# A change to a kernel

A Trainium2 kernel in Tile for eight cores. Each change is traced through the code before it is run; then its result is given, and at the end why.

## The inputs

From the reference program:

~~~python
D_MODEL = 1024
BATCH = 1
SEQ = 1024
DEPTH = 1
DEC_BATCH = 1
DEC_SEQ = 256
PAST_LEN = 128
GRID_W = 64
N_HEADS_NA = 8
HEAD_DIM = 64
NA_WIDTH = N_HEADS_NA * HEAD_DIM
NA_KH = 8
NA_KW = 16
N_FOURIER_GROUPS = 4
FOURIER_GROUP_DIM = 128
FOURIER_WIDTH = N_FOURIER_GROUPS * FOURIER_GROUP_DIM
IN_WIDTH = 3 * NA_WIDTH + FOURIER_WIDTH + 2 * D_MODEL
SPLITS = (NA_WIDTH, 2 * NA_WIDTH, 3 * NA_WIDTH, 3 * NA_WIDTH + FOURIER_WIDTH,
          3 * NA_WIDTH + FOURIER_WIDTH + D_MODEL)
N_EXPERTS = 16
EXPERT_FF = 2048
EC_CAPACITY_FACTOR = 2
RMS_EPS = 1e-6
kernel_name = "hybrid_na_fnet_ec_encoder"
_drawn_inputs = setup_float32
def setup_float32(seed: int = 0) -> dict:
    key = jax.random.key(0)
    ks = jax.random.split(key, 16)
    f32 = jnp.float32
    nrm = lambda k, shape, s: jax.random.normal(k, shape, f32) * s
    return {
        "x_prompt": nrm(ks[0], (BATCH, SEQ, D_MODEL), 1.0),
        "x_sample": nrm(ks[1], (DEC_BATCH, DEC_SEQ, D_MODEL), 1.0),
        "norm1_g": 1.0 + nrm(ks[2], (DEPTH, D_MODEL), 0.02),
        "w_in": nrm(ks[3], (DEPTH, D_MODEL, IN_WIDTH), D_MODEL ** -0.5),
        "q_norm_g": 1.0 + nrm(ks[4], (DEPTH, HEAD_DIM), 0.02),
        "k_norm_g": 1.0 + nrm(ks[5], (DEPTH, HEAD_DIM), 0.02),
        "rpb": nrm(ks[6], (DEPTH, N_HEADS_NA, 2 * NA_KH - 1, 2 * NA_KW - 1), 0.5),
        "w_na_out": nrm(ks[7], (DEPTH, NA_WIDTH, D_MODEL), NA_WIDTH ** -0.5),
        "w_fourier": nrm(ks[8], (DEPTH, FOURIER_WIDTH, D_MODEL), FOURIER_WIDTH ** -0.5),
        "w_out": nrm(ks[9], (DEPTH, D_MODEL, D_MODEL), D_MODEL ** -0.5),
        "norm2_g": 1.0 + nrm(ks[10], (DEPTH, D_MODEL), 0.02),
        "w_router": nrm(ks[11], (DEPTH, D_MODEL, N_EXPERTS), D_MODEL ** -0.5),
        "w_gate_e": nrm(ks[12], (DEPTH, N_EXPERTS, D_MODEL, EXPERT_FF), D_MODEL ** -0.5),
        "w_up_e": nrm(ks[13], (DEPTH, N_EXPERTS, D_MODEL, EXPERT_FF), D_MODEL ** -0.5),
        "w_down_e": nrm(ks[14], (DEPTH, N_EXPERTS, EXPERT_FF, D_MODEL), EXPERT_FF ** -0.5),
    }
def setup_float32(seed=0):
    import zlib
    import numpy as np
    out = dict(_drawn_inputs(seed))
    spreads = {}
    factors = {'norm1_g': 4.265, 'q_norm_g': 7.334, 'k_norm_g': 8.0, 'norm2_g': 3.862}
    for name, (base, spread) in spreads.items():
        noise = np.random.default_rng([zlib.crc32(name.encode()), seed]).standard_normal(out[name].shape)
        drawn = base * np.exp(spread * noise) if base else spread * noise
        out[name] = __import__('jax').numpy.asarray(drawn.astype(out[name].dtype))
    for name, factor in factors.items():
        out[name] = (out[name] * factor).astype(out[name].dtype)
    return out
def setup_inputs():
    return {k: jnp.asarray(v).astype(jnp.bfloat16) for k, v in setup_float32(0).items()}
~~~

## The kernel

This version passes the check below. Parts that the changes do not touch are left out, as marked.

~~~python
import numpy as np
import ml_dtypes
import concourse.bass as bass
from concourse import mybir
from concourse.kernels.custom_comms.operand import get_peer_info
from concourse.libnrt import PhysicalAddress, logical_to_physical_core_id
A = mybir.AluOpType
F = mybir.ActivationFunctionType
X = mybir.AxisListType.X
F32 = mybir.dt.float32
F16 = mybir.dt.float16
BF = mybir.dt.bfloat16
# ... lines 13 to 15 left out
K = 1024
# ... lines 17 to 20 left out
def _consts():
# ... lines 22 to 29 left out
    for nm, v in (("coss", np.cos(th)), ("sins", np.sin(th))):
        hi = v.astype(np.float16)
        lo = (v - hi).astype(np.float16)
# ... lines 33 to 35 left out
    cd, sd = np.cos(th), np.sin(th)
    m = np.zeros((128, 2, 128))
    for h in range(2):
        m[0:64, h] = cd[h * 64:(h + 1) * 64]
        m[64:128, h] = -sd[h * 64:(h + 1) * 64]
    hi = m.astype(np.float16)
    c["cd"] = np.stack([hi, (m - hi).astype(np.float16)], 1).reshape(128, 512)
    c["id16"] = np.eye(128, dtype=np.float16)
    c["idf"] = np.eye(128, dtype=np.float32)
# ... lines 45 to 52 left out
    cc = np.arange(64)
    c0 = np.clip(cc - 8, 0, 48)
    col = (cc[None, :] >= c0[:, None]) & (cc[None, :] < c0[:, None] + 16)
    col = np.concatenate([col, col], 0)
    tm = np.where(col[:, None, :], 0.0, NEG) * np.ones((1, 16, 1))
    c["tmask"] = tm.reshape(128, 1024).astype(ml_dtypes.bfloat16)
# ... lines 59 to 62 left out
    c["imask"] = ti.reshape(128, 640).astype(ml_dtypes.bfloat16)
    sg = np.ones((128, 2), np.float32) / 32.0
    sg[64:128, 1] *= -1.0
    c["sgn"] = sg
    return c
def kernel(tc, ins, outs):
    nc = tc.nc
# ... lines 70 to 77 stand in the diff
    pid_p = P.partition_id()
    pool_cm = tc.sbuf_pool(name="main", bufs=1)
    pool = pool_cm.__enter__()
    def t(name, shape, dt, off):
        return pool.tile(shape, dt, name=name, tag=name, offset=int(off * K))
    CB = 203.5
    cbo = [0]
    def ct(name, shape, dt):
# ... lines 86 to 90 left out
        return pool.tile(shape, dt, name=name, tag=name, offset=int(CB * K) + o)
    id16 = ct("id16", [128, 128], F16)
    idb = ct("idb", [128, 128], BF)
    idf = ct("idf", [128, 128], F32)
    cdm = ct("cdm", [128, 2, 2, 128], F16)
    iot = ct("iot", [128, 128], F16)
    ss = ct("ss", [128, 10], F32)
    rstd = ct("rstd", [128, 10], F32)
    sso = ct("sso", [128, 2], F32)
    rso = ct("rso", [128, 2], F32)
    mhalf = ct("mhalf", [128, 32], F32)
    g1 = ct("g1", [128, 8], F32)
    g1b = ct("g1b", [128, 8], BF)
    ms = ct("ms", [128, 20], F32)
    rq = ct("rq", [128, 20], F32)
    st2 = ct("st2", [128, 2, 8], F32)
# ... lines 107 to 118 left out
    one16 = ct("one16", [128, 1], F16)
    onef = ct("onef", [128, 1], F32)
    sgn = ct("sgn", [128, 2], F32)
    man = tc.manual_schedule(engines={mybir.EngineType.SP, mybir.EngineType.PE, mybir.EngineType.DVE, mybir.EngineType.Activation})
    man.__enter__()
    xn = {i: t("xn%d" % i, [128, 1024], BF, 2 * i) for i in (8, 9)}
    xTs = t("xTs", [128, 8, 256], BF, 0)
    pay = t("pay", [128, 1024], BF, 4)
    xTp = t("xTp", [128, 8, 1024], BF, 72)
    rst8 = t("rst8", [128, 8, 1], F32, 178)
    xo = t("xo", [128, 1024], BF, 195.5)
    xs = t("xs", [32, 1024], BF, 197.5)
    wraw = t("wraw", [128, 8, 256], BF, 92)
    whi = t("whi", [128, 8, 256], F16, 96)
# ... lines 133 to 140 stand in the diff
    SY.dma_start(out=xn[8][:], in_=ins["x_sample"][0, 0:128, :])
    SY.dma_start(out=xn[9][:], in_=ins["x_sample"][0, 128:256, :])
# ... lines 143 to 158 stand in the diff
    V.memset(onef[:], 1.0)
# ... lines 160 to 166 stand in the diff
    coss = t("coss", [128, 2, 2, 256], F16, 173)
    sins = t("sins", [128, 2, 2, 256], F16, 175)
    P.iota(iot[:], [[1, 128]], base=0, channel_multiplier=0, allow_small_or_imprecise_dtypes=True)
    g2c = t("g2c", [128, 8], BF, 201.5)
# ... lines 171 to 176 stand in the diff
        if kind == "d":
            tl = t("w%d%s%d" % (e, kind, c), [128, 4, 1024], BF, off)
            SY.dma_start(out=tl[:], in_=wd[0, e, c * 512:(c + 1) * 512, :].rearrange("(i p) d -> p i d", p=128))
        else:
            src = wg if kind == "g" else wu
            tl = t("w%d%s%d" % (e, kind, c), [128, 8, 512], BF, off)
            SY.dma_start(out=tl[:], in_=src[0, e, :, c * 512:(c + 1) * 512].rearrange("(k p) f -> p k f", p=128))
        W[e, kind, c] = tl
    def gate(n, ap):
        SY.dma_start(out=gated[n:n + 1, 0:ap.shape[-1]], in_=ap)
    ps_cm = tc.psum_pool(name="ps1", bufs=1)
    pp = ps_cm.__enter__()
    def ps(shape, dt=F32):
        return pp.tile(shape, dt, name="ps", tag="ps", bufs=4)
    sqj = t("sqj", [128, 1024], BF, 70)
# ... lines 192 to 196 left out
    sq = t("sq", [128, 10, 2, 64], F32, 126)
# ... lines 198 to 200 left out
    kk = t("kk", [128, 10, 4, 64], F16, 141)
    QT = t("QT", [128, 1280], F16, 146)
    KH = t("KH", [128, 1280], F16, 148.5)
    KL = t("KL", [128, 1280], F16, 151)
# ... lines 205 to 215 stand in the diff
        pz = ps([128, 256])
        nl = 128 if i < 8 else 256
        for k in range(8):
            lt = xTp[:, i, k * 128:(k + 1) * 128] if i < 8 else xTs[:, k, (i - 8) * 128:(i - 7) * 128]
            T.matmul(pz[:], lt, whi[:, k, 0:256], start=(k == 0), stop=False, skip_group_check=True)
# ... lines 221 to 227 stand in the diff
        pv = pz[:, 128:192].unsqueeze(1).to_broadcast([128, 2, 64])
        V.tensor_scalar(vv[:, i], pv, rs(i), None, A.mult)
        if i >= 8:
            V.scalar_tensor_tensor(vvl[:, i - 8], pv, rs(i), vv[:, i], A.mult, A.subtract)
            V.scalar_tensor_tensor(ffl[:, i - 8, :], pz[:, 192:256], rs(i), ff[:, i, :], A.mult, A.subtract)
# ... lines 233 to 241 stand in the diff
        n = b - a
        zf = zqk[:, a:b].rearrange("p t h d -> p (t h) d")
        qnf = qn[:, a:b].rearrange("p t h d -> p (t h) d")
        V.tensor_tensor(qnf, zf, rq[:, 2 * a:2 * b].unsqueeze(2).to_broadcast([128, 2 * n, 64]), A.mult)
        V.tensor_copy(kk[:, a:b, 0:2, :], qn[:, a:b, 1, :].unsqueeze(2).to_broadcast([128, n, 2, 64]))
        P.tensor_tensor(tq[:, a:b], qn[:, a:b, 0, :], ggb[:].unsqueeze(1).to_broadcast([128, n, 64]), A.mult)
        V.tensor_tensor(kk[:, a:b, 2, :], qn[:, a:b, 1, :], kk[:, a:b, 1, :], A.subtract)
# ... lines 249 to 255 stand in the diff
    xgt = t("xgt", [128, 8, 32], F32, 110)
    xg = t("xg", [128, 8, 192], F16, 116)
    def own_norm():
# ... lines 259 to 282 stand in the diff
        V.tensor_tensor(xgt[:], pxs[:], g1[:].unsqueeze(2).to_broadcast([128, 8, 32]), A.mult)
        V.tensor_copy(xg[:, :, 128:160], xgt[:])
        V.tensor_tensor(xg[:, :, 160:192], xgt[:], xg[:, :, 128:160], A.subtract)
    def qkT(a, b):
        for n, (src, dst) in enumerate(((lambda i: qq[:, i, :], QT),
                                        (lambda i: kk[:, i, 0:2, :], KH),
                                        (lambda i: kk[:, i, 2:4, :], KL))):
            pt = ps([128, b - a, 128], F16)
            for i in range(a, b):
                s_ = src(i)
                if n:
                    s_ = s_.rearrange("p a b -> p (a b)")
                T.transpose(pt[:, i - a, :], s_, id16[:])
            o_ = dst[:, a * 128:b * 128].rearrange("p (t c) -> p t c", c=128)
            if n < 2 or a == 0:
                S.activation(o_, pt[:], F.Copy)
            else:
                V.tensor_copy(o_, pt[:])
    S.activation(gsl[:, 0:1], onef[:], F.Exp)
    S.activation(sqj[:], xo[:], F.Square, accum_out=sso[:, 0:1])
    pto = ps([128, 8, 128], BF)
# ... lines 304 to 343 stand in the diff
        if n in (2, 4, 6, 8):
# ... lines 345 to 355 stand in the diff
            qknorm(6, 8)
            qknorm2(4, 6)
    wgf = t("wgf", [128, 8, 1024], BF, 0)
    wga = t("wga", [128, 8, 1024], BF, 72)
    for tl, c in ((wgf, 3072), (wga, 2048)):
        for h in range(2):
            SY.dma_start(out=tl[:, 4 * h:4 * h + 4], in_=w_in[0, h * 512:(h + 1) * 512, c:c + 1024].rearrange("(k p) c -> p k c", p=128))
    wna = t("wna", [128, 8, 1024], BF, 28)
    wf = t("wf", [128, 4, 1024], BF, 20)
    wo = t("wo", [128, 8, 1024], BF, 44)
    SY.dma_start(out=g2c[:], in_=ins["norm2_g"][0, :].rearrange("(k p) -> p k", p=128))
    SY.dma_start(out=wrb[:], in_=ins["w_router"][0].rearrange("(k p) e -> p k e", p=128))
    SY.dma_start(out=cdm[:], in_=cd["cd"][:, :].rearrange("p (l h c) -> p l h c", l=2, h=2))
    snd1 = t("snd1", [128, 8, 192], F16, 184)
# ... lines 370 to 372 left out
    def exchange(*xs_):
        with tc.collective(replica_groups=G8, shared_outs=[o for o, _, _ in xs_], sems=1) as cc:
            inc = 0
            for o, i, kw in xs_:
                inc += cc.remote_dma_broadcast_einops(o, i, remote_sem=cc.sems[0], **kw)
            cc.wait_inc(cc.sems[0], inc, acquire=[o for o, _, _ in xs_])
# ... lines 379 to 385 left out
    def four_a(q):
        pf = ps([128, 2, 192])
# ... lines 388 to 392 left out
        sl = slice(2 * q, 2 * q + 2)
# ... lines 394 to 398 left out
    def four_b(a):
        po = ps([128, 2, 192])
# ... lines 401 to 408 left out
    def gpair(n):
        g, w = (1, wgf) if n < 4 else (0, wga)
        a = 2 * (n % 4)
        po = ps([128, 2, 192])
# ... lines 413 to 420 left out
    def scores(b):
        if b < 8:
            if 2 <= b <= 5:
                k0, nk, bias, nv = (b - 2) * 128, 640, Tint[:, 0:10, :], 576
            else:
                j0 = {0: 7, 1: 5, 6: 3, 7: 1}[b]
                k0, nk, bias, nv = (0 if b < 2 else 512), 512, Tm[:, j0:j0 + 8, :], 512
        else:
            j0 = 7 if b == 8 else 5
            k0, nk, bias, nv = 1024, 256, Tm[:, j0:j0 + 4, :], 256
        bias = bias.rearrange("p a b -> p (a b)")
        sc = pp.tile([128, 640], F32, name="sc", tag="sc", bufs=2)
        for (o, w) in ((0, min(nk, 512)), (512, nk - 512)):
            if w <= 0:
                continue
            q_ = QT[:, b * 128:(b + 1) * 128]
            T.matmul(sc[:, o:o + w], idb[:], bias[:, o:o + w], start=True, stop=False)
            T.matmul(sc[:, o:o + w], q_, KH[:, k0 + o:k0 + o + w], start=False, stop=False)
            T.matmul(sc[:, o:o + w], q_, KL[:, k0 + o:k0 + o + w], start=False, stop=True)
        return sc, nk, nv, k0 // 128
    def smax(b, st):
        sc, nk, nv, kt = st
        mo = 182.75 + (b % 3) / 32
        nmx = t("nmx%d" % b, [128, 2], F32, mo)
        V.tensor_reduce(nmx[:, 0:1], sc[:, 0:nv], X, A.max, negate=True)
        return nmx
    def sexp(b, st, nmx):
        sc, nk, nv, kt = st
        pr = t("pr%d" % b, [128, 640], F16, 96 + 1.25 * (b % 3))
        sm_ = t("sm%d" % b, [128, 2], F32, 182.75 + (b % 3) / 32 + 0.125)
        S.activation(pr[:, 0:nk], sc[:, 0:nk], F.Exp, bias=nmx[:, 0:1], scale=1.0, accum_out=sm_[:, 0:1])
        return pr, sm_
    def snorm(b, nk, pr, sm_):
# ... lines 454 to 461 stand in the diff
        ft = ff[:, k, :]
        for (h, tr) in ((0, cosp), (64, sinp)):
            T.matmul(pab[h:h + 64, 0:512], ft, tr[:, k, 0:512], start=(k == 0), stop=(k == 7))
            T.matmul(pab[h:h + 64, 512:513], ft, tr[:, k, 512:513], start=(k == 0), stop=(k == 7))
    pas = ps([128, 256])
    for k in range(2):
        fh, fl = ff[:, 8 + k, :], ffl[:, k, :]
        for (h, tr) in ((0, coss), (64, sins)):
# ... lines 470 to 485 stand in the diff
    gate(2, rc1[0:1, 0, 0:32])
    SY.dma_start(out=wf[:], in_=ins["w_fourier"][0].rearrange("(h p) d -> p h d", p=128))
    for h in range(2):
        SY.dma_start(out=wna[h * 64:(h + 1) * 64], in_=ins["w_na_out"][0].rearrange("(h p) d -> p h d", p=64))
    SY.dma_start(out=wo[:], in_=ins["w_out"][0].rearrange("(h p) d -> p h d", p=128))
# ... lines 491 to 494 left out
    for b in range(10):
        nk, kt = ST_[b][1], ST_[b][3]
        nt, pr = nk // 128, PR_[b][0]
        ptp = ps([128, 5, 128], F16)
        for j in range(nt):
            T.transpose(ptp[:, j, :], pr[:, j * 128:(j + 1) * 128], id16[:])
        pts = t("pts%d" % b, [128, 5, 128], F16, 99.75 + 1.25 * (b % 3))
        h = nt // 2
        V.tensor_copy(pts[:, 0:h], ptp[:, 0:h])
        S.activation(pts[:, h:nt], ptp[:, h:nt], F.Copy)
        if b + 1 < 10:
            snorm(b + 1, ST_[b + 1][1], *PR_[b + 1])
        if b + 2 < 10:
            ST_[b + 2] = scores(b + 2)
            nmx = smax(b + 2, ST_[b + 2])
        if b == 2:
            qkT(8, 10)
# ... lines 512 to 519 left out
        po = ps([128, 128])
        for j in range(nt):
            T.matmul(po[:], vv[:, kt + j].rearrange("p a b -> p (a b)"), pts[:, j, :], start=(j == 0), stop=(j == nt - 1 and b < 8))
        if b >= 8:
            for j in range(nt):
                T.matmul(po[:], vvl[:, j].rearrange("p a b -> p (a b)"), pts[:, j, :], start=False, stop=(j == nt - 1))
        if b < 8:
            d_, p_ = snd2[:, b, 0:128], po[:]
        else:
            d_, p_ = snd2[:, 4 * (b - 8):4 * (b - 8) + 4, 128:160], po[:].rearrange("p (s f) -> p s f", f=32)
        S.activation(d_, p_, F.Copy, scale=0.5)
        if b + 2 < 10:
            PR_[b + 2] = sexp(b + 2, ST_[b + 2], nmx)
        V.scalar_tensor_tensor(d_[64:128], p_[64:128], 0.5, d_[64:128], A.mult, A.subtract)
    exchange((rc2[:], snd2[:], A2A))
    four_b(6)
# ... lines 536 to 543 stand in the diff
    pp = ps_cm.__enter__()
    def ps(shape, dt=F32):
        return pp.tile(shape, dt, name="ps", tag="ps", bufs=5)
    BK = ((0, 3), (3, 6), (6, 8))
    mT = t("mT", [128, 8, 192], F16, 170)
    for (a, b) in BK:
        po = ps([128, 3, 160])
        for m in range(a, b):
            for k in range(8):
                T.matmul(po[:, m - a, :], wna[:, k, m * 128:(m + 1) * 128], rc2[:, k, :], start=(k == 0), stop=(k == 7))
        V.scalar_tensor_tensor(t1[:, a:b], th[:, 0, a:b], 1.0, po[:, 0:b - a], A.add, A.mult)
        V.tensor_tensor(mT[:, a:b, 0:160], t1[:, a:b], t2[:, a:b], A.add)
        V.tensor_tensor(msm[:, a:b], t1[:, a:b, 128:160], mT[:, a:b, 128:160], A.subtract)
        V.tensor_tensor(mT[:, a:b, 160:192], msm[:, a:b], t2[:, a:b, 128:160], A.add)
    x2T = t("x2T", [128, 8, 160], F32, 165)
    x2q = t("x2q", [128, 8, 160], F16, 115)
    selb = t("selb", [48, 2, 128], BF, 155.5)
    P.dma_start(out=selb[:], in_=cd["sel"][bass.ds(pid_p, 1), :, :].rearrange("o e (j m) -> (o e) j m", j=2))
    tie = t("tie", [128, 128], F32, 156)
    P.dma_start(out=tie[:], in_=cd["tie"][:, :])
# ... lines 564 to 617 stand in the diff
    V.tensor_tensor(ar[:], aff[:], a3[:, :, 0], A.subtract)
    V.tensor_copy(a3[:, :, 1], ar[:])
    V.tensor_tensor(a3[:, :, 2], ar[:], a3[:, :, 1], A.subtract)
    pat = ps([48, 160], BF)
    T.transpose(pat[:, 0:128], a3[:, 0].rearrange("p a b -> p (a b)"), idb[:])
    T.transpose(pat[:, 128:160], a3[0:32, 1].rearrange("p a b -> p (a b)"), idb[0:32, 0:32])
    affT = t("affT", [48, 160], BF, 177)
    S.activation(affT[:], pat[:], F.Copy)
# ... lines 626 to 648 stand in the diff
    abc = t("abc", [128, 2, 1024], F32, 138.5)
    abs_ = t("abs", [128, 2, 256], F32, 146.5)
    affs = t("affs", [48, 8, 32], BF, 180.5)
    pc = ps([128, 10, 2])
    for R in range(8):
        T.matmul(pc[:, R, :], affa[:, R, 0:128], selb[:, :, 0], start=True, stop=True)
    def abc_mm(j):
        for h in range(2):
            pb = ps([128, 4, 128])
# ... lines 658 to 662 left out
            else:
                S.activation(o_, pb[:], F.Copy)
    abc_mm(0)
    S.activation(affs[:], affa[:, :, 128:160], F.Copy)
# ... lines 667 to 669 left out
    def sample_cols():
        pq = ps([128, 2, 2])
        for q in range(2):
            T.matmul(pq[:, q, :], affs[:, 4 * q:4 * q + 4, :].rearrange("p a b -> p (a b)"), selb[:, :, 0], start=True, stop=True)
        pbs = ps([128, 2, 8, 32])
        for j in range(2):
            T.matmul(pbs[:, j], selb[:, j, :], affa[:, :, 128:160], start=True, stop=True)
        S.activation(abs_[:], pbs[:].rearrange("p j a b -> p j (a b)"), F.Copy)
        pcs = ps([32, 8, 2])
        for R in range(8):
            T.matmul(pcs[:, R, :], affa[:, R, 128:160], selb[:, :, 0], start=True, stop=True)
        S.activation(acols[:], pq[:], F.Copy)
        S.activation(gcols[:], pcs[:], F.Copy)
    def compare(cmp, row, acl, J, nb):
        lo, hi = J * 128, J * 128 + 128
        if J > 0:
            V.tensor_scalar(cmp[:, 0:lo], row[:, 0:lo], acl, None, A.is_lt)
        V.scalar_tensor_tensor(cmp[:, lo:hi], row[:, lo:hi], acl, tie[:], A.subtract, A.is_lt)
        if J < nb - 1:
# ... lines 689 to 691 left out
    def rank_cmp(j, J):
        n = ncmp[0]
        ncmp[0] += 1
        cmp = t("cmp%d_%d" % (j, J), [128, 1024], F16, (148.5, 150.5, 152.5, 136)[n % 4])
        lo, hi = J * 128, J * 128 + 128
        row, acl = abc[:, j, :], acol[:, J, j:j + 1]
        V.scalar_tensor_tensor(cmp[:, lo:hi], row[:, lo:hi], acl, tie[:], A.subtract, A.is_lt)
        if 4 <= J < 7:
            V.tensor_scalar(cmp[:, hi:1024], row[:, hi:1024], acl, 0.0, A.is_le, A.add, accum_out=rsm[:, j, J:J + 1])
        elif J < 4:
            V.tensor_scalar(cmp[:, hi:1024], row[:, hi:1024], acl, None, A.is_le)
            S.activation(junk[:, hi:1024], cmp[:, hi:1024], F.Copy, accum_out=rsm[:, j, J:J + 1])
        return cmp
    def rank_sum(prk, cmp, J):
        for I in range(J, 8):
            T.matmul(prk[:, I:I + 1], cmp[:, I * 128:(I + 1) * 128], one16[:], start=(J == 0 and I == 0), stop=(J == I),
                     skip_group_check=True)
# ... lines 709 to 714 left out
        return r
    prk0 = pp.tile([128, 8], F32, name="cb1", tag="cb1", bufs=1)
    for J in range(8):
# ... lines 718 to 736 stand in the diff
    STo = t("STo", [128, 2, 1024], BF, 178)
    SSo = t("SSo", [32, 2, 256], BF, 182)
    pgs = pp.tile([128, 4], F32, name="pgs", tag="cb0", bufs=1)
    def sum_sample(cs):
        prs = ps([32, 8])
        for q in range(2):
            for R in range(8):
                T.matmul(prs[:, R:R + 1], cs[q][:, R * 32:(R + 1) * 32], one16[:], start=(q == 0 and R == 0), stop=(q == 1),
                         skip_group_check=True)
# ... lines 746 to 750 left out
    def onehots(j, prk):
        V.tensor_tensor(rk[:, j], prk[:], rsm[:, j], A.subtract)
        V.tensor_tensor(rk[:, j], rk[:, j], rcst[:], A.add)
        for R in range(8):
            V.tensor_scalar(Sm[:, j, R, :], iot[:], rk[:, j, R:R + 1], None, A.is_equal)
    def gather_s(j):
        pgm = ps([128, 8, 32])
        for m in range(8):
            for R in range(8):
                T.matmul(pgm[:, m, :], h2sa[:, R, m * 128:(m + 1) * 128], Ss[:, j, R], start=(R == 0), stop=(R == 7))
        V.tensor_tensor(xe[:, :, j, 128:160], pgm[:], g2f[:].unsqueeze(2).to_broadcast([128, 8, 32]), A.mult)
    def gather(j, *hs):
        for h in hs:
            pg = ps([128, 4, 128])
            for R in range(8):
                for m in range(4):
                    T.matmul(pg[:, m, :], h2a[:, R, (4 * h + m) * 128:(4 * h + m + 1) * 128], Sm[:, j, R],
                             start=(R == 0 and m == 0), stop=(R == 7), skip_group_check=True)
            for m in range(4):
                o_, c_ = xe[:, 4 * h + m, j, 0:128], g2f[:, 4 * h + m:4 * h + m + 1]
                if m % 2 == 0:
                    V.tensor_scalar(o_, pg[:, m, :], c_, None, A.mult)
                else:
                    S.activation(o_, pg[:, m, :], F.Copy, scale=c_)
    def gate_slots(j):
        for R in range(8):
            T.matmul(pgs[:, j:j + 1], Sm[:, j, R, :], gcol[:, R, j:j + 1], start=(R == 0), stop=(R == 7))
        for R in range(8):
            T.matmul(pgs[0:32, 2 + j:3 + j], Ss[:, j, R, :], gcols[:, R, j:j + 1], start=(R == 0), stop=(R == 7))
        V.tensor_copy(gsl[:, j:j + 1], pgs[:, j:j + 1])
        V.tensor_copy(gsl[0:32, 2 + j:3 + j], pgs[0:32, 2 + j:3 + j])
    def slot_major(j):
        pst = ps([128, 8, 128], F16)
        pss = ps([32, 8, 32], F16)
        for R in range(8):
            T.transpose(pst[:, R, :], Sm[:, j, R, :], id16[:])
        for R in range(8):
            T.transpose(pss[:, R, :], Ss[:, j, R, :], id16[0:32, 0:32])
        V.tensor_copy(STo[:, j, :].rearrange("p (a b) -> p a b", b=128), pst[:])
# ... lines 790 to 806 stand in the diff
    yeT = t("yeT", [128, 8, 160], BF, 146)
    yal, yas = [], []
    aTs = [t("aT%d" % j, [128, 16, 160], BF, (165, 141)[j]) for j in range(2)]
    def up(j, i):
        c, o = i // 4, (i % 4) * 128
        pgu = ps([128, 2, 160])
        for n, kind in enumerate(("g", "u")):
            for k in range(8):
                T.matmul(pgu[:, n, :], W[j, kind, c][:, k, o:o + 128], xe[:, k, j, :], start=(k == 0), stop=(k == 7))
        sg = t("sg%d_%d" % (j, i), [128, 160], F32, 156.5 + 0.625 * (i % 2))
        S.activation(sg[:], pgu[:, 0, :], F.Silu)
        V.tensor_tensor(aTs[j][:, i, :], sg[:], pgu[:, 1, :], A.mult)
    def down(j):
        for (a, b) in BK:
            py = ps([128, 3, 160])
# ... lines 822 to 825 left out
            S.activation(yeT[:, a:b], py[:, 0:b - a], F.Copy)
    def emit(j):
        pt = ps([128, 8, 128], BF)
        pts_ = ps([32, 8, 128], BF)
        for m in range(8):
            T.transpose(pt[:, m, :], yeT[:, m, 0:128], idb[:])
        for m in range(8):
            T.transpose(pts_[:, m, :], yeT[:, m, 128:160], idb[:])
        ys = t("ys%d" % j, [128, 8, 128], BF, 150 + 2 * j)
        yss = t("yss%d" % j, [32, 8, 128], BF, 154 + 2 * j)
        V.tensor_scalar(ys[:, 0:4], pt[:, 0:4], gsl[:, j:j + 1], None, A.mult)
        S.activation(ys[:, 4:8], pt[:, 4:8], F.Copy, scale=gsl[:, j:j + 1])
        V.tensor_scalar(yss[:], pts_[:], gsl[0:32, 2 + j:3 + j], None, A.mult)
        ya = t("ya%d" % j, [128, 8, 128], BF, 161 + 2 * j)
        ysa = t("ysa%d" % j, [32, 8, 128], BF, 158 + 9.5 * j)
        exchange((ya[:], ys[:], A2A), (ysa[:], yss[:], A2A))
# ... lines 842 to 845 left out
    for i in range(16):
# ... lines 847 to 853 left out
        if i == 11:
            prs1 = sum_sample(cms1)
            onehots(1, prk1)
# ... lines 857 to 862 stand in the diff
    ST = t("ST", [128, 8, 2, 1024], BF, 104)
    SS = t("SS", [32, 8, 2, 256], BF, 170)
    AGJ = dict(repeat="R p j f -> S p R j f")
    for i in range(16):
# ... lines 867 to 871 left out
        if i == 12:
            fin = t("fin", [128, 10, 1024], BF, 0)
            P.memset(fin[:], 0.0)
        if i == 4:
            exchange((ST[:], STo[:], AGJ), (SS[:], SSo[:], AGJ))
# ... lines 877 to 882 left out
    for n, (a, b) in enumerate(PIECES):
        if n < 3:
            pcb.append(pp.tile([128, 4, 128], F32, name="cb%d" % n, tag="cb%d" % n, bufs=1))
        else:
            pcb.append(ps([128, 2, 128]))
    def combine(j, n):
        a, b = PIECES[n]
        for tau in range(a, b):
            for R in range(8):
                if tau >= 8:
                    l_, r_ = SS[:, R, j, (tau - 8) * 128:(tau - 7) * 128], yas[j][:, R, :]
                else:
                    l_, r_ = ST[:, R, j, tau * 128:(tau + 1) * 128], yal[j][:, R, :]
                T.matmul(pcb[n][:, tau - a, :], l_, r_, start=(j == 0 and R == 0 and tau == a), stop=(j == 1 and R == 7),
                         skip_group_check=True)
# ... lines 898 to 901 left out
    with tc.collective(replica_groups=G8, shared_outs=[fin[:]], sems=5) as cc:
        for arm in tc.SwitchCoreId([mybir.EngineType.Pool], n=128):
# ... lines 904 to 907 left out
            for n, (a, b) in enumerate(PIECES):
                if me == 0:
                    if n == 0:
                        cc.wait_entry_barrier(synchronizes=[fin[:]])
                    P.tensor_copy(fin[:, a:b, 0:128], yo[:, a:b])
                    continue
                for tau in range(a, b):
                    cc.remote_dma(fin[:, tau, me * 128:(me + 1) * 128], yo[:, tau, :], remote_sem=cc.sems[n],
                                  pid=peer.peer_pid, routing_id=peer.peer_routing_id, dma_engine_mask=peer.peer_dma_mask)
            if me == 0:
                per = sum(get_peer_info(PhysicalAddress.from_phys(logical_to_physical_core_id(base + q)), root)
                          .peer_dma_mask.bit_count() for q in range(1, 8))
                for n, (a, b) in enumerate(PIECES):
                    cc.wait_inc(cc.sems[n], (b - a) * per, acquire=[fin[:, a:b]])
# ... lines 922 to 929 left out
~~~

## The check

Each version is built for the chip and then run in the instruction-level simulator with its race detector on. The run must end, and the outputs must be finite and agree with the reference within bounds. A version can fail by a data race, a semaphore race, a deadlock, NaN or inf, wrong values, a read of memory that it has not written, or a refusal by the build. The simulator fills memory that was never written with NaN and refuses most reads of bytes that still belong to an earlier tile. Tile gives a tile its slot at its first write; tiles of one tag take their slots in the order in which the code first writes them, while other ready work may be reordered; a deadlock over slots is found when the kernel is built.

## Change 1, to the kernel above

~~~diff
--- before.py
+++ after.py
@@ -70,8 +70,7 @@
     V, S, P, T, SY = nc.vector, nc.scalar, nc.gpsimd, nc.tensor, nc.sync
     dbg = outs[2:]
     cd = {k: nc.inline_tensor(v, name="c_" + k) for k, v in _consts().items()}
-    scr = nc.dram_tensor("rpb_scr", [128, 16, 160], BF)
-    xsd = nc.dram_tensor("xsd", [8, 32, 128], F32)
+    scr = nc.dram_tensor("rpb_scr", [64, 640], BF)
     gated = nc.dram_tensor("gate_scr", [4, 128], F16)
     gatedb = nc.dram_tensor("gateb_scr", [1, 128], BF)
     pid_sy = SY.partition_id()
@@ -133,8 +132,8 @@
     wlo = t("wlo", [128, 8, 256], F16, 100)
     w_in = ins["w_in"]
     P.dma_start(out=g1b[:], in_=ins["norm1_g"][0, :].rearrange("(k p) -> p k", p=128))
-    SY.dma_start(out=id16[:], in_=cd["id16"][:, :])
-    SY.dma_start(out=xo[:], in_=ins["x_prompt"][0, :, :])
+    S.dma_start(out=xo[:], in_=ins["x_prompt"][0, :, :])
+    S.dma_start(out=id16[:], in_=cd["id16"][:, :])
     for (dst, base, w) in ((0, 0, 64), (64, 512, 64), (128, 1024, 64), (192, 1536, 64)):
         SY.dma_start(out=wraw[:, :, dst:dst + w],
                      in_=w_in[0, :, bass.ds(pid_sy * 64 + base, 64)].rearrange("(k p) c -> p k c", p=128))
@@ -143,16 +142,11 @@
     gq = t("gq", [128, 64], BF, 182.75)
     gk = t("gk", [128, 64], BF, 183)
     ggb = t("ggb", [128, 64], F32, 183.25)
-    P.dma_start(out=gq[:], in_=ins["q_norm_g"][0, :].partition_broadcast(128))
-    P.dma_start(out=gk[:], in_=ins["k_norm_g"][0, :].partition_broadcast(128))
-    P.dma_start(out=idf[:], in_=cd["idf"][:, :])
-    rpp = t("rpp", [128, 16, 160], BF, 64)
-    rpr = t("rpr", [128, 15, 31], BF, 69)
+    rpp = t("rpp", [64, 640], BF, 64)
     Tm = t("Tm", [128, 16, 64], BF, 179.5)
     Tint = t("Tint", [128, 10, 64], BF, 181.5)
     tmk = t("tmk", [128, 1024], BF, 62)
     imk = t("imk", [128, 640], BF, 193)
-    P.dma_start(out=rpr[:], in_=ins["rpb"][0, bass.ds(pid_p, 1), :, :].rearrange("o a b -> (o a) b").partition_broadcast(128))
     V.tensor_copy(idb[:], id16[:])
     V.memset(mhalf[:], -0.5)
     V.memset(one16[:], 1.0)
@@ -160,7 +154,8 @@
     V.memset(rsm[:], 0.0)
     for J in range(8):
         V.memset(rcst[:, J:J + 1], 128.0 * (7 - J))
-    V.tensor_copy(g1[:], g1b[:])
+    V.memset(sso[:], 1.0)
+    V.memset(rpp[:], 0.0)
     CW = 8 * 514 * 2 / K
     cosp = t("cosp", [128, 8, 514], F16, 156.5)
     sinp = t("sinp", [128, 8, 514], F16, 156.5 + CW)
@@ -171,6 +166,8 @@
     g2f = t("g2f", [128, 8], F32, 201.5 + 1 / 32)
     wrb = t("wrb", [128, 8, 16], BF, 201.5 + 2 / 32)
     wr = t("wr", [128, 8, 16], F32, 202)
+    wrh = t("wrh", [128, 8, 16], F16, 202.5)
+    wrl = t("wrl", [128, 8, 16], F16, 202.75)
     wg, wu, wd = ins["w_gate_e"], ins["w_up_e"], ins["w_down_e"]
     W = {}
     def wchunk(e, kind, c, off):
@@ -205,11 +202,12 @@
     def rs(i):
         return rst8[:, i, :] if i < 8 else rstd[:, i:i + 1]
     def xtrans(i):
-        S.activation(sqj[:], xn[i][:], F.Square, accum_out=ss[:, i:i + 1])
         pt = ps([128, 8, 128], BF)
         for k in range(8):
             T.transpose(pt[:, k, :], xn[i][:, k * 128:(k + 1) * 128], idb[:])
         V.tensor_copy(xTs[:, :, (i - 8) * 128:(i - 7) * 128], pt[:])
+    def xrow(i):
+        S.activation(sqj[:], xn[i][:], F.Square, accum_out=ss[:, i:i + 1])
         V.tensor_scalar(rstd[:, i:i + 1], ss[:, i:i + 1], 1.0 / 1024, EPS, A.mult, A.add)
         P.tensor_tensor(rstd[:, i:i + 1], rstd[:, i:i + 1], mhalf[:, 0:1], A.pow)
     def zstep(i):
@@ -221,7 +219,7 @@
             T.matmul(pz[:, 0:nl], lt, wlo[:, k, 0:nl], start=False, stop=(k == 7), skip_group_check=True)
         S.activation(zqk[:, i], pz[:, 0:128].rearrange("p (a b) -> p a b", a=2), F.Copy, scale=rs(i))
         S.activation(ff[:, i, :], pz[:, 192:256], F.Copy, scale=rs(i))
-        if 6 <= i < 8:
+        if True:
             for h in range(2):
                 S.activation(sqj[:, 0:64], pz[:, h * 64:h * 64 + 64], F.Square, scale=rs(i),
                              accum_out=ms[:, 2 * i + h:2 * i + h + 1])
@@ -233,9 +231,6 @@
     def qknorm(a, b):
         n = b - a
         zf = zqk[:, a:b].rearrange("p t h d -> p (t h) d")
-        if a != 6:
-            P.tensor_tensor(sq[:, a:b].rearrange("p t h d -> p (t h) d"), zf, zf, A.mult)
-            V.tensor_reduce(ms[:, 2 * a:2 * b], sq[:, a:b].rearrange("p t h d -> p (t h) d"), X, A.add)
         V.tensor_scalar(rq[:, 2 * a:2 * b], ms[:, 2 * a:2 * b], 1.0 / 64, EPS, A.mult, A.add)
         P.tensor_tensor(rq[:, 2 * a:2 * b], rq[:, 2 * a:2 * b], mhalf[:, 0:2 * n], A.pow)
     def qknorm2(a, b):
@@ -249,7 +244,6 @@
         P.tensor_copy(kk[:, a:b, 3, :], kk[:, a:b, 2, :])
         V.tensor_copy(qq[:, a:b, 0:64], tq[:, a:b])
         V.tensor_tensor(qq[:, a:b, 64:128], tq[:, a:b], qq[:, a:b, 0:64], A.subtract)
-    V.memset(sso[:], 1.0)
     xoh = t("xoh", [128, 1024], F16, 184)
     xsf = t("xsf", [32, 1024], F32, 188)
     xoT = t("xoT", [128, 8, 160], BF, 104)
@@ -259,24 +253,12 @@
         S.activation(sqj[0:32], xs[:], F.Square, accum_out=sso[0:32, 1:2])
         V.tensor_scalar(rso[:, 1:2], sso[:, 1:2], 1.0 / 1024, EPS, A.mult, A.add)
         P.tensor_tensor(rso[:, 1:2], rso[:, 1:2], mhalf[:, 0:1], A.pow)
-    def own_scale():
-        S.activation(xoh[:], xo[:], F.Copy, scale=rso[:, 0:1])
-        S.activation(xsf[:], xs[:], F.Copy, scale=rso[0:32, 1:2])
     def own_T():
-        pxo = ps([128, 8, 128], BF)
-        for m in range(8):
-            T.transpose(pxo[:, m, :], xo[:, m * 128:(m + 1) * 128], idb[:])
-        S.activation(xoT[:, :, 0:128], pxo[:], F.Copy)
         pxs = ps([128, 8, 32], BF)
         for m in range(8):
             T.transpose(pxs[:, m, :], xs[:, m * 128:(m + 1) * 128], idb[0:32, 0:32])
         S.activation(xoT[:, :, 128:160], pxs[:], F.Copy)
-    def own_xg():
-        pxo = ps([128, 8, 128], F16)
-        for m in range(8):
-            T.transpose(pxo[:, m, :], xoh[:, m * 128:(m + 1) * 128], id16[:])
-        for k in range(8):
-            S.activation(xg[:, k, 0:128], pxo[:, k], F.Copy, scale=g1[:, k:k + 1])
+    def own_xs():
         pxs = ps([128, 8, 32])
         for m in range(8):
             T.transpose(pxs[:, m, :], xsf[:, m * 128:(m + 1) * 128], idf[0:32, 0:32])
@@ -304,40 +286,53 @@
     for k in range(8):
         T.transpose(pto[:, k, :], xo[:, k * 128:(k + 1) * 128], idb[:])
     V.tensor_copy(pay[:].rearrange("p (a b) -> p a b", b=128), pto[:])
+    V.tensor_copy(g1[:], g1b[:])
+    V.tensor_copy(xoT[:, :, 0:128], pay[:].rearrange("p (a b) -> p a b", b=128))
     V.tensor_scalar(rso[:, 0:1], sso[:, 0:1], 1.0 / 1024, EPS, A.mult, A.add)
-    P.tensor_tensor(rso[:, 0:1], rso[:, 0:1], mhalf[:, 0:1], A.pow)
     A2A = dict(rearrange="R p S f -> S p R f")
     AG = dict(repeat="R p f -> S p R f")
     with tc.collective(replica_groups=G8, shared_outs=[xTp[:], rst8[:]], sems=1) as cc:
         inc = cc.remote_dma_broadcast_einops(xTp[:], pay[:], remote_sem=cc.sems[0], **AG)
+        P.tensor_tensor(rso[:, 0:1], rso[:, 0:1], mhalf[:, 0:1], A.pow)
         inc += cc.remote_dma_broadcast_einops(rst8[:], rso[:, 0:1], remote_sem=cc.sems[0], **AG)
         cc.wait_inc(cc.sems[0], inc, acquire=[xTp[:], rst8[:]])
     SY.dma_start(out=gatedb[0:1, 32:64], in_=pay[0:1, 0:32])
     SY.dma_start(out=xs[:], in_=ins["x_sample"][0, bass.ds(pid_sy * 32, 32), :])
+    SY.dma_start(out=rpp[:, 79:544], in_=ins["rpb"][0, bass.ds(pid_sy, 1), :, :].rearrange("o a b -> (o a b)").partition_broadcast(64))
+    SY.dma_start(out=gq[:], in_=ins["q_norm_g"][0, :].partition_broadcast(128))
+    SY.dma_start(out=gk[:], in_=ins["k_norm_g"][0, :].partition_broadcast(128))
+    SY.dma_start(out=idf[:], in_=cd["idf"][:, :])
+    V.tensor_scalar(xoh[:], xo[:], rso[:, 0:1], None, A.mult)
+    pxo = ps([128, 8, 128], F16)
+    for m in range(8):
+        T.transpose(pxo[:, m, :], xoh[:, m * 128:(m + 1) * 128], id16[:])
     for k in range(8):
         S.activation(whi[:, k, 0:256], wraw[:, k, 0:256], F.Copy, scale=g1[:, k:k + 1])
         V.scalar_tensor_tensor(wlo[:, k, 0:256], wraw[:, k, 0:256], g1[:, k:k + 1], whi[:, k, 0:256], A.mult, A.subtract)
-        if k == 3:
+        if k == 4:
             xtrans(8)
         if k == 7:
             xtrans(9)
-    V.tensor_tensor(ggb[:], gq[:], gk[:], A.mult)
-    V.tensor_scalar(ggb[:], ggb[:], 0.125, None, A.mult)
-    V.memset(rpp[:], 0.0)
-    V.tensor_copy(rpp[0:64, 0:15, 64:95], rpr[0:64])
-    V.tensor_copy(rpp[64:128, 1:16, 64:95], rpr[64:128])
+            for i in (8, 9):
+                xrow(i)
+    for k in range(8):
+        if k < 5:
+            S.activation(xg[:, k, 0:128], pxo[:, k], F.Copy, scale=g1[:, k:k + 1])
+        else:
+            V.tensor_scalar(xg[:, k, 0:128], pxo[:, k], g1[:, k:k + 1], None, A.mult)
     SY.dma_start(out=gatedb[0:1, 0:32], in_=xTp[0:1, 0, 0:32])
-    SY.dma_start(out=scr[:, :, :], in_=rpp[:])
     SY.dma_start(out=cosp[:], in_=cd["cosp"][:, :].rearrange("(k p) c -> p k c", p=128))
-    SY.dma_start(out=tmk[:], in_=cd["tmask"][:, :])
-    SY.dma_start(out=imk[:], in_=cd["imask"][:, :])
-    for h in range(2):
-        skew = bass.AP(tensor=scr, offset=h * 64 * 2560 + 79, ap=[[2559, 64], [160, 16], [1, 64]])
-        SY.dma_start(out=Tm[h * 64:(h + 1) * 64], in_=skew)
-    SY.dma_start(out=sinp[:], in_=cd["sinp"][:, :].rearrange("(k p) c -> p k c", p=128))
-    for tl, nm in ((coss, "coss"), (sins, "sins")):
-        SY.dma_start(out=tl[:], in_=cd[nm][:, :].rearrange("(k p) (h c) -> p k h c", p=128, h=2))
-    SY.dma_start(out=sgn[:], in_=cd["sgn"][:, :])
+    def late_loads():
+        SY.dma_start(out=scr[:, :], in_=rpp[:])
+        SY.dma_start(out=tmk[:], in_=cd["tmask"][:, :])
+        SY.dma_start(out=imk[:], in_=cd["imask"][:, :])
+        for h in range(2):
+            skew = bass.AP(tensor=scr, offset=63 + (1 - h) * 31, ap=[[639, 64], [31, 16], [1, 64]])
+            SY.dma_start(out=Tm[h * 64:(h + 1) * 64], in_=skew)
+        SY.dma_start(out=sinp[:], in_=cd["sinp"][:, :].rearrange("(k p) c -> p k c", p=128))
+        for tl, nm in ((coss, "coss"), (sins, "sins")):
+            SY.dma_start(out=tl[:], in_=cd[nm][:, :].rearrange("(k p) (h c) -> p k h c", p=128, h=2))
+        SY.dma_start(out=sgn[:], in_=cd["sgn"][:, :])
     ZO = (8, 9, 0, 1, 2, 3, 4, 5, 6, 7)
     for n in range(10):
         zstep(ZO[n])
@@ -345,11 +340,17 @@
             qknorm(ZO[n - 2], ZO[n - 2] + 2)
         elif n in (3, 5, 7):
             qknorm2(ZO[n - 3], ZO[n - 3] + 2)
-        if n == 2:
+        if n == 1:
+            V.tensor_tensor(ggb[:], gq[:], gk[:], A.mult)
+            V.tensor_scalar(ggb[:], ggb[:], 0.125, None, A.mult)
+            late_loads()
+        if n == 3:
             own_norm()
-        if n == 4:
-            own_scale()
-        if n == 6:
+        if n == 5:
+            S.activation(xsf[:], xs[:], F.Copy, scale=rso[0:32, 1:2])
+        if n == 8:
+            own_xs()
+        if n == 8:
             V.tensor_tensor(Tm[:], Tm[:], tmk[:].rearrange("p (a b) -> p a b", b=64), A.add)
         if n == 9:
             qkT(0, 4)
@@ -454,8 +455,6 @@
         V.reciprocal(sm_[:, 1:2], sm_[:, 0:1])
         V.tensor_scalar(pr[:, 0:nk], pr[:, 0:nk], sm_[:, 1:2], None, A.mult)
     ST_, PR_ = {}, {}
-    ST_[0] = scores(0)
-    nmx = smax(0, ST_[0])
     V.tensor_tensor(Tint[:], Tm[:, 3:13, :], imk[:].rearrange("p (a b) -> p a b", b=64), A.add)
     pab = pp.tile([128, 640], F32, name="sc", tag="sc", bufs=2)
     for k in range(8):
@@ -470,16 +469,16 @@
             T.matmul(pas[h:h + 64], fh, tr[:, k, 0, :], start=(k == 0), stop=False)
             T.matmul(pas[h:h + 64], fl, tr[:, k, 0, :], start=False, stop=False)
             T.matmul(pas[h:h + 64], fh, tr[:, k, 1, :], start=False, stop=(k == 1))
-    PR_[0] = sexp(0, ST_[0], nmx)
+    ST_[0] = scores(0)
     qknorm2(6, 8)
-    own_xg()
+    S.activation(snd1[:, 4:8, 0:128], pab[:, 512:0:-1].rearrange("p (s f) -> p s f", f=128), F.Copy, scale=sgn[:, 1:2])
     V.tensor_scalar(snd1[:, 0:4, 0:128], pab[:, 0:512].rearrange("p (s f) -> p s f", f=128), sgn[:, 0:1], None, A.mult)
-    S.activation(snd1[:, 4:8, 0:128], pab[:, 512:0:-1].rearrange("p (s f) -> p s f", f=128), F.Copy, scale=sgn[:, 1:2])
     pasv = pas[:].rearrange("p (s f) -> p s f", f=32)
     V.tensor_scalar(snd1[:, :, 128:160], pasv, 1.0 / 16, None, A.mult)
     V.scalar_tensor_tensor(snd1[:, :, 160:192], pasv, 1.0 / 16, snd1[:, :, 128:160], A.mult, A.subtract)
+    PR_[0] = sexp(0, ST_[0], smax(0, ST_[0]))
+    qkT(4, 8)
     ST_[1] = scores(1)
-    qkT(4, 8)
     snorm(0, ST_[0][1], *PR_[0])
     PR_[1] = sexp(1, ST_[1], smax(1, ST_[1]))
     exchange((rc1[:], snd1[:], A2A))
@@ -536,8 +535,10 @@
     gpair(7)
     V.tensor_tensor(wr[:], wrb[:], g2c[:].unsqueeze(2).to_broadcast([128, 8, 16]), A.mult)
     V.tensor_copy(g2f[:], g2c[:])
+    V.tensor_copy(wrh[:], wr[:])
+    V.tensor_tensor(wrl[:], wr[:], wrh[:], A.subtract)
     gate(0, rc2[0:1, 0, 0:32])
-    for kind, c, o in (("g", 1, 96), ("u", 1, 0), ("g", 2, 8), ("u", 2, 72), ("g", 3, 80), ("u", 3, 20)):
+    for kind, c, o in (("g", 1, 96), ("u", 1, 0), ("g", 2, 8), ("u", 2, 72)):
         wchunk(0, kind, c, o)
     ps_cm.__exit__(None, None, None)
     ps_cm = tc.psum_pool(name="ps2", bufs=1, reuse_waits="tile")
@@ -564,54 +565,57 @@
     V.memset(st2[:], 1.0)
     pl = pp.tile([128, 2, 17], F32, name="cb2", tag="cb2", bufs=1)
     V.memset(pl[:], 0.0)
+    x2h = t("x2h", [128, 8, 160], F16, 159.5)
+    x2l = t("x2l", [128, 8, 160], F16, 162)
     def logits(a):
-        for k in (a, a + 1):
-            T.matmul(pl[:, 0, 0:16], x2T[:, k, 0:128], wr[:, k, :], start=(k == 0), stop=(k == 7), skip_group_check=True)
-        for k in (a, a + 1):
-            T.matmul(pl[:, 0, 16:17], x2q[:, k, 0:128], one16[:], start=False, stop=(k == 7), skip_group_check=True)
-        for k in (a, a + 1):
-            T.matmul(pl[0:32, 1, 0:16], x2T[:, k, 128:160], wr[:, k, :], start=False, stop=(k == 7), skip_group_check=True)
-        for k in (a, a + 1):
-            T.matmul(pl[0:32, 1, 16:17], x2q[:, k, 128:160], one16[:], start=False, stop=(k == 7), skip_group_check=True)
-    pw = {a: ps([128, 2, 192]) for a in (0, 2, 4)}
+        for o, n, w in ((0, 128, 0), (128, 32, 1)):
+            for k in (a, a + 1):
+                for l_, r_ in ((x2h, wrh), (x2h, wrl), (x2l, wrh)):
+                    T.matmul(pl[0:n, w, 0:16], l_[:, k, o:o + n], r_[:, k, :], start=(k == 0 and w == 0 and l_ is x2h and r_ is wrh),
+                             stop=False, skip_group_check=True)
+                T.matmul(pl[0:n, w, 16:17], x2q[:, k, o:o + n], one16[:], start=False, stop=(k == 7), skip_group_check=True)
+    def tok_T(src, pts_, lo, n):
+        for m in range(8):
+            T.transpose(pts_[:, m, :], src[:, m, lo:lo + n], id16[:])
+    pw = {a: ps([128, 2, 192]) for a in (0, 2, 4, 6)}
     def wo_mm(a, ks):
         for m in (a, a + 1):
             for k in ks:
                 T.matmul(pw[a][:, m - a, :], wo[:, k, m * 128:(m + 1) * 128], mT[:, k, :],
                          start=(k == 0 and m == a), stop=(k == 7), skip_group_check=True)
+    def x2_add(a):
+        V.tensor_tensor(x2T[:, a:a + 2], pw[a][:, :, 0:160], xoT[:, a:a + 2], A.add)
+        V.tensor_tensor(x2T[:, a:a + 2, 128:160], x2T[:, a:a + 2, 128:160], pw[a][:, :, 160:192], A.add)
+        S.activation(x2h[:, a:a + 2], x2T[:, a:a + 2], F.Copy)
+        S.activation(x2q[:, a:a + 2], x2T[:, a:a + 2], F.Square, scale=0.0625)
+    def x2_lo(a):
+        V.tensor_tensor(x2l[:, a:a + 2], x2T[:, a:a + 2], x2h[:, a:a + 2], A.subtract)
     for a in (0, 2, 4):
         wo_mm(a, range(6))
     for a in range(0, 8, 2):
-        if a == 6:
-            pw[a] = ps([128, 2, 192])
         wo_mm(a, range(6 if a < 6 else 0, 8))
-        po = pw[a]
-        V.tensor_tensor(x2T[:, a:a + 2], po[:, :, 0:160], xoT[:, a:a + 2], A.add)
-        V.tensor_tensor(x2T[:, a:a + 2, 128:160], x2T[:, a:a + 2, 128:160], po[:, :, 160:192], A.add)
-        S.activation(x2q[:, a:a + 2], x2T[:, a:a + 2], F.Square, scale=0.0625)
+        x2_add(a)
         if a >= 2:
-            logits(a - 2)
-    logits(6)
+            x2_lo(a - 2)
+    x2_lo(6)
+    for a in range(0, 8, 2):
+        logits(a)
     def b16(ap):
         return ap.unsqueeze(2).to_broadcast([128, 2, 16])
     V.tensor_scalar(st2[:, :, 1], pl[:, :, 16], 0.25, EPS, A.mult, A.add)
     P.tensor_tensor(st2[:, :, 2], st2[:, :, 1], mhalf[:, 0:2], A.pow)
-    x2p = t("x2p", [128, 1024], F32, 157)
-    x2s = t("x2s", [32, 1024], F32, 161)
     h2p = t("h2p", [128, 1024], F16, 173)
     h2s = t("h2s", [32, 1024], F16, 175)
-    pop = [ps([128, 512]) for h in range(2)]
-    def pop_mm(h, ks):
-        for k in ks:
-            T.matmul(pop[h][:], mT[:, k, 0:128], wo[:, k, h * 512:h * 512 + 512], start=False, stop=(k == 7))
-    for h in range(2):
-        T.matmul(pop[h][:], idb[:], xo[:, h * 512:h * 512 + 512], start=True, stop=False)
-    pop_mm(0, range(8))
-    pop_mm(1, range(3))
+    pth = ps([128, 8, 128], F16)
+    psh = ps([32, 8, 128], F16)
+    tok_T(x2h, pth, 0, 128)
+    tok_T(x2h, psh, 128, 32)
     V.tensor_reduce(st2[:, :, 3], pl[:, :, 0:16], X, A.max, negate=True)
     V.tensor_tensor(st2[:, :, 6], st2[:, :, 3], st2[:, :, 2], A.mult)
     for i in range(2):
         S.activation(aff[:, i], pl[:, i, 0:16], F.Exp, bias=st2[:, i, 6:7], scale=st2[:, i, 2:3], accum_out=st2[:, i, 4:5])
+    h2pv = h2p[:].rearrange("p (a b) -> p a b", b=128)
+    S.activation(h2pv, pth[:], F.Copy, scale=st2[:, 0, 2:3])
     V.reciprocal(st2[:, :, 5], st2[:, :, 4])
     V.tensor_tensor(aff[:], aff[:], b16(st2[:, :, 5]), A.mult)
     V.tensor_copy(a3[:, :, 0], aff[:])
@@ -626,23 +630,12 @@
     affa = t("affa", [48, 8, 160], BF, 178)
     h2a = t("h2a", [128, 8, 1024], F16, 104)
     h2sa = t("h2sa", [32, 8, 1024], F16, 120)
-    pop_mm(1, range(3, 8))
-    pos_ = [ps([32, 512]) for h in range(2)]
-    def pos_mm(h, ks=range(8)):
-        sl = slice(h * 512, h * 512 + 512)
-        for k in ks:
-            T.matmul(pos_[h][:], mT[:, k, 128:160], wo[:, k, sl], start=(k == 0), stop=False)
-        if k == 7:
-            T.matmul(pos_[h][:], idb[0:32, 0:32], xs[:, sl], start=False, stop=True)
-    for h in range(2):
-        sl = slice(h * 512, h * 512 + 512)
-        S.activation(h2p[:, sl], pop[h][:], F.Copy, scale=st2[:, 0, 2:3])
-        V.tensor_copy(x2p[:, sl], pop[h][:])
-    pos_mm(0)
+    S.activation(h2s[:].rearrange("p (a b) -> p a b", b=128), psh[:], F.Copy, scale=st2[0:32, 1, 2:3])
     cc_cm = tc.collective(replica_groups=G8, shared_outs=[affa[:], h2a[:], h2sa[:]], sems=3)
     cc = cc_cm.__enter__()
     i0 = cc.remote_dma_broadcast_einops(affa[:], affT[:], remote_sem=cc.sems[0], **AG)
     i1 = cc.remote_dma_broadcast_einops(h2a[:], h2p[:], remote_sem=cc.sems[1], **AG)
+    i2 = cc.remote_dma_broadcast_einops(h2sa[:], h2s[:], remote_sem=cc.sems[2], **AG)
     cc.wait_inc(cc.sems[0], i0, acquire=[affa[:]])
     if dbg:
         SY.dma_start(out=dbg[0][:, :, :], in_=affa[:])
@@ -718,19 +711,13 @@
         rank_sum(prk0, rank_cmp(0, J), J)
         if J == 0:
             sample_cols()
-        if J < 4:
-            pos_mm(1, (2 * J, 2 * J + 1))
         if J == 3:
-            for h in range(2):
-                sl = slice(h * 512, h * 512 + 512)
-                S.activation(h2s[:, sl], pos_[h][:], F.Copy, scale=st2[0:32, 1, 2:3])
             abc_mm(1)
-    i2 = cc.remote_dma_broadcast_einops(h2sa[:], h2s[:], remote_sem=cc.sems[2], **AG)
     cc.wait_inc(cc.sems[1], i1, acquire=[h2a[:]])
     cc.wait_inc(cc.sems[2], i2, acquire=[h2sa[:]])
     cc_cm.__exit__(None, None, None)
     gate(1, h2sa[0:1, 0, 0:32])
-    for kind, c, o in (("d", 0, 28), ("d", 1, 36), ("d", 2, 44), ("d", 3, 52)):
+    for kind, c, o in (("g", 3, 80), ("u", 3, 20), ("d", 0, 28), ("d", 1, 36), ("d", 2, 44), ("d", 3, 52)):
         wchunk(0, kind, c, o)
     xsl = t("xsl", [128, 8, 128], F32, 188)
     xss = t("xss", [128, 2, 128], F32, 192)
@@ -790,17 +777,23 @@
         V.tensor_copy(SSo[:, j, :].rearrange("p (a b) -> p a b", b=32), pss[:])
     onehots(0, prk0)
     cms0 = cmp_sample(0)
-    for h in range(2):
-        V.tensor_copy(x2s[:, h * 512:h * 512 + 512], pos_[h][:])
     gather(0, 0)
     onehots_s(0, sum_sample(cms0))
     gather(0, 1)
     S.activation(gcol[:], acol[:], F.Copy)
     gather_s(0)
     S.activation(gsl[:, 0:1], onef[:], F.Silu)
-    exchange((xsl[:], x2p[:].rearrange("p (s f) -> p s f", s=8), A2A),
-             (xsd[:, :, :], x2s[:].rearrange("p (s f) -> p s f", s=8), dict(rearrange="R p S f -> S R p f")))
-    P.dma_start(out=xss[:], in_=xsd[:, :, :].rearrange("(q r) p d -> (r p) q d", q=2))
+    xh = t("xh", [128, 8, 160], F16, 170)
+    xl = t("xl", [128, 8, 160], F16, 172.5)
+    exchange((xh[:], x2h[:], A2A), (xl[:], x2l[:], A2A))
+    def residual(n):
+        pr_ = ps([128, 4, 128])
+        nt = 4 if n < 2 else 2
+        for q in range(nt):
+            for z, src in enumerate((xh, xl)):
+                l_ = src[:, 4 * n + q, 0:128] if n < 2 else src[:, 4 * q:4 * q + 4, 128:160]
+                T.matmul(pr_[:, q, :], l_, id16[:], start=(z == 0), stop=(z == 1))
+        S.activation(xsl[:, 4 * n:4 * n + 4] if n < 2 else xss[:], pr_[:, 0:nt], F.Copy)
     for kind, c, o in (("g", 0, 64), ("u", 0, 88), ("g", 1, 96), ("u", 1, 0), ("g", 2, 8), ("u", 2, 72), ("g", 3, 80),
                        ("u", 3, 20), ("d", 0, 28), ("d", 1, 36), ("d", 2, 44), ("d", 3, 52)):
         wchunk(1, kind, c, o)
@@ -857,6 +850,8 @@
             onehots_s(1, prs1)
         if i == 13:
             gate_slots(0)
+        if i in (9, 10, 12):
+            residual({9: 0, 10: 1, 12: 2}[i])
     gather(1, 0, 1)
     gather_s(1)
     down(0)
~~~

### Trace

1. Hunks, in order.
- `scr` becomes [64,640]; `xsd` goes.
- `xo` and `id16` load on the Activation queue.
- `rpp` becomes [64,640] at 64 KiB; `rpr` goes; `gq`, `gk`, `idf` and the rpb load move to SP after the first collective.
- `sso` and `rpp` memsets move up; `wrh`, `wrl` are new at 202.5 and 202.75.
- `xtrans` splits off `xrow`; every `zstep` accumulates into `ms`.
- `xoT` is copied from `pay`; `xg` is filled early from `pxo`; `late_loads` is new.
- `scores(0)`, `sexp(0)` and `qkT(4, 8)` change order around `pab` (tag `sc`).
- W chunks g3, u3 load later. Logits use `x2h`/`x2l`; `pop`, `pos_`, `x2p`, `x2s` go; `pth`, `psh` appear; `i2` is issued early.
- The residual travels as `xh`/`xl` and is transposed by `residual` at i = 9, 10, 12.

2. Does the flat rpb layout give the same `Tm`? Row data is 15·31 = 465 values, and 79+465 = 544, as in `rpp[:, 79:544]`. The skew reads address 639p + 63 + (1−h)·31 + 31j + x, so inside row p the position is 63 − p + (1−h)·31 + 31j + x. Subtracting 79 for h=0 gives 31j + 15 + x − p, the old row j and column. For h=1 it gives 31(j−1) + 15 + x − p, the old shift by one row. The smallest position is 0 (p=63, h=1, j=0, x=0), the largest 63+31+465+63 = 622 < 640. Where |x−p| > 15 a neighbouring row's finite value arrives instead of zero, but `tmask` adds NEG there. For j=15, h=0 the in-window positions are 544..574, and for j=0, h=1 they are 48..78: both memset zeros. Values agree.

3. Who writes `rpp` before `scr`? `V.memset(rpp[:], 0.0)`, then the SP DMA, then `scr` in `late_loads`; Tile tracks all three. `ggb` is computed at n=1 from `gq`, `gk`, loaded before; its first reader is `qknorm2(8,10)` at n=3. `idf` is loaded before `own_xs` at n=8. `Tm` is loaded at n=1 and masked at n=8.

4. The first collective now holds `P.tensor_tensor(rso...)` between two broadcasts. The rst8 broadcast reads `rso` after it in program order, and Tile supplies the dependency. `sso` is set before the Square with `accum_out=sso[:, 0:1]`, so that memset cannot wipe the sum.

5. PSUM pool ps1: `ps` has 4 one-bank slots, `sc` 2×2 banks, 8 in all. `pxo` (8·128·2 = 2048 B) stays live across `xtrans(8)`, `xtrans(9)`. Live before the zsteps at worst: `pto`, then `pxo` with one or two `pt`. DVE frees the first two by copies preceding the `xg` evacuation, so no cycle. PE transposes of `xoh` wait on DVE's scaling, which waits on Pool's pow; none waits back on PE.

6. `ms`: each i writes columns 2i and 2i+1 from pz[:,0:64] and pz[:,64:128], scaled by rs(i) before squaring, which is what `zqk` squared gave. `qknorm(a,b)` reads 2a..2b after both zsteps: n=2 reads 8, 9 (done at n=0, 1); n=9 reads 6, 7 (n=8, 9). Nothing is unwritten.

7. Is the `sc` order safe? First writes are now `pab`, `scores(0)`, `scores(1)`. The third takes `pab`'s slot, whose readers (`snd1` on ScalarE and VectorE) precede `sexp(0)` and depend on no later PE work. `scores(0)` needs keys 0..511, from `qkT(0, 4)`. `scores(2)` needs 640 keys, and `qkT(4, 8)` precedes it. `qkT(4, 8)` needs `qknorm2(6,8)`, issued before. Closed.

8. `xg` occupies 116–119 and is now written before the zsteps. The offsets of `zqk`, `qn`, `tq`, `qq` are left out, so an overlap cannot be formed here. Printed neighbours `xoT` (104–106.5), `xgt` (110–111), `sq` (126) are clear.

9. Bits in `pl`. The Trainium skill's PSUM page says `first_mm` clears the bits of the whole bank over the quadrants written, not data. Only k=0, w=0, `x2h`×`wrh` has start. Column 16 and columns 17..33 then find clear bits, overwrite, and accumulate after. Partitions 32..127 of w=1 keep the memset zeros. The logits columns never get stop=True, but the same page says `last_mm` has no observable effect, and `skip_group_check=True` is passed. The dropped term is lo×lo, near 2^-22 relative, so ranking keeps close to fp32 inputs.

10. Space: `wrl` ends at 203.0, below 203.5. `x2h` is 8·160·2 = 2560 B, 159.5–162; `x2l` 162–164.5; `x2T` starts at 165; `selb`, `tie` end at 156.5. `x2_add` follows matmuls that need all of `mT`, so `t1`, `t2` reads are over whatever their hidden place. ps2 has 5+3 = 8 banks; `pw[6]` takes its slot only at first write.

11. `h2p` from `pth`: transposing x2h[:, m, 0:128] gives [token, feature] for block m; `h2pv` places it at m·128. `psh` does the 32 sample rows. `i2` uses its own sems[2] and the `h2sa` already listed in shared_outs.

12. `xh` 170–172.5 and `xl` 172.5–175 overlie `mT` and `h2p` (173–175). That exchange begins after `cc_cm.__exit__`, with `h2p` a tracked source; peers' writes go through the collective's shared_outs. `SS` at 170 arrives in the next loop's i=4, after residual's readers at i=9, 10, 12. `ya0` at 161 comes after the x2h sends.

13. Is `residual` right? A2A gives xh[feature, R, token]. lhsT = xh[:, R, 0:128] with identity yields [token, feature], matching `xsl[:, R]`. For n=2, src[:, 4q:4q+4, 128:160] orders columns (r, token), matching the old `(r p) q d`. Each q finishes z=0, 1 before the next start clears the bank bits, so sums survive.

14. That n=2 stationary operand is [128,4,32] with step 160, unflattened, while other multi-dim stationary operands here (among them `affs`, `vv`) are flattened. The SBUF page says an operand is a start and step/num pairs in up to four dims, with partitions from dim 0 only; this obeys that. 128 columns match the 128 output partitions. Whether the builder wants a two-dim lhsT is not shown by the printed lines.

15. The chunks g3, u3 now follow `gate(1, ...)` on SP, yet precede `up` at c=3; their slots at 80 and 20 held weights already consumed. No wait was lost with `pos_mm`, whose tiles have no remaining reader.

16. Weighing: no printed line shows a fault. The riskiest new access is `residual`'s strided stationary read of `xh`, closed on data by the exchange and the dim-0 rule; a build refusal there is the main remaining chance, then the unseen neighbours of `xg`. The forecast is a pass.

Verdict before the run: it passes the check (chance of passing: 68 in 100).

### Result

The version was refused by the build.

~~~text
AssertionError: matmul: the stationary operand (lhsT) lowers to [[1280, 128], [160, 4], [1, 32]], which must be a [K, M] pattern with exactly one free dimension (got 3 dims including the partition dim); slice or rearrange lhsT so its free dims merge (the compiler back end: "RHS AP can only have one free dimension")
~~~

## Trying a fix

The builder wants a stationary operand with one free dimension. The refused pattern is `src[:, 4 * q:4 * q + 4, 128:160]` in `residual(2)`, new in change 1: `xh` and `xl` are [128, 8, 160], so the partition step is 1280, four blocks lie 160 apart, and each gives 32 elements. Since 160 is not 32, the free dims cannot merge. Step 14 saw this pattern but left the question open. The other slices, `src[:, 4 * n + q, 0:128]`, are one run. This repair puts four sample blocks side by side in 128 columns. `residual(0)` and `residual(1)` are the only readers of columns 0:128, so rows 0 and 1 of those columns can hold the packed blocks, with no new tile beside unseen neighbours.

~~~diff
--- before.py
+++ after.py
@@ -790,7 +790,11 @@
         pr_ = ps([128, 4, 128])
         nt = 4 if n < 2 else 2
+        if n == 2:
+            for src in (xh, xl):
+                for q in range(2):
+                    V.tensor_copy(src[:, q, 0:128].rearrange("p (r f) -> p r f", f=32), src[:, 4 * q:4 * q + 4, 128:160])
         for q in range(nt):
             for z, src in enumerate((xh, xl)):
-                l_ = src[:, 4 * n + q, 0:128] if n < 2 else src[:, 4 * q:4 * q + 4, 128:160]
+                l_ = src[:, 4 * n + q if n < 2 else q, 0:128]
                 T.matmul(pr_[:, q, :], l_, id16[:], start=(z == 0), stop=(z == 1))
         S.activation(xsl[:, 4 * n:4 * n + 4] if n < 2 else xss[:], pr_[:, 0:nt], F.Copy)
~~~

Every stationary slice in `residual` becomes 128 adjacent columns, in the old (r, token) order, so the refusal goes. Four VectorE copies are added. Each reads columns 128:160 and writes columns 0:128, so no byte overlaps; they follow the acquired arrival and the matmuls at i = 9 and 10. No space is added. The refusal stopped the build early, so a hidden address overlap, slot deadlock or race elsewhere in this large change may still show. Chance of passing: 66 in 100.

The patched version passed the check.

The pass confirms that packing four sample blocks into 128 adjacent columns lets the version build, and that the copies raise no race and keep the values within bounds; the patched version was not run on a chip. The patch cures the fault and keeps the residual's new route. It gives up the prompt data in rows 0 and 1, which only `residual(0)` reads (`residual(1)` reads rows 4 to 7), so `residual(2)` must stay after `residual(0)`.

## Why change 1 failed

The rule comes from the message: free dims of a stationary operand must merge into one, which needs the outer step to equal the inner step times the inner count (here the inner step is 1, so the inner extent). The Trainium skill's SBUF page allows later dims in general; the builder is narrower here. Before the change these lines held no matmul: the sample residual went through `xsd` and reached `xss` by `P.dma_start`, so no stationary operand was strided.

On a chip. The build refuses this version, so no program exists and nothing reaches a chip.

The trace in hindsight. Step 14 had the right line and the right pattern, "[128,4,32] with step 160, unflattened", and noted that `affs` and `vv` are flattened. It then took the SBUF page's general operand form as support and left the builder's demand as unknown. What was not checked was whether those flattened operands could merge and this one could: in `affs`, [48, 8, 32], the step 32 meets the extent 32, while here it does not.

The kernel also copies `affa[:, :, 128:160]` into `affs` before using it as lhsT, yet passes `affa[:, :, 128:160]` itself as the moving operand. The `affs` copy was the printed sign.

Step 16 named the access as the riskiest and a build refusal there as the main remaining chance, which was right; its statement that no printed line shows a fault was false, since the `l_` line for n = 2 is the fault. The dim-0 rule, by which it closed the access on data, concerns partitions and does not settle how many free dims lhsT may have. Step 11 stands: its `src[:, m, lo:lo + n]` operands have one free dim, and the patched version keeps them.

Step 5 has a false detail that did not decide the result: of the tiles that it lists, `pto` is freed by a VectorE copy before the `xg` evacuation, but `pxo` is freed only by that evacuation, on ScalarE and VectorE. `pto`, `pxo` and two `pt` fit the four slots either way.

To carry over. When a change feeds a matmul's lhsT from a slice with several free dims, check that each outer step equals the next inner step times its count, so that they merge into one; a copy into a dense tile before an existing matmul is a sign of that limit.
